# A change to a kernel

A Trainium2 kernel in Tile. Each change is traced through the code before it is run; then its result is given, and at the end why.

## The inputs

From the reference program:

~~~python
D_MODEL = 1024
BATCH = 1
SEQ = 1024
DEPTH = 1
N_HEADS = 8
HEAD_DIM = 64
ATT_WIDTH = N_HEADS * HEAD_DIM
PATTERNS = ((128, 1), (512, 4), (2048, 16))
SSM_GROUPS = 16
SSM_GROUP_CH = 16
SSM_WIDTH = SSM_GROUPS * SSM_GROUP_CH
SSM_STATE = 64
D_FF = 2048
CONV_W = 3
IN_WIDTH = 3 * ATT_WIDTH + SSM_WIDTH + 2 * D_MODEL
EPS = 1e-6
NEG_INF = -1e30
kernel_name = "gated_dilated_attn_s5_hybrid_block"
_drawn_inputs = setup_inputs
def setup_inputs(seed: int = 0) -> dict:
    key = jax.random.key(seed)
    ks = jax.random.split(key, 32)
    f32 = jnp.float32
    L, D, G, N, C = DEPTH, D_MODEL, SSM_GROUPS, SSM_STATE, SSM_GROUP_CH
    nrm = lambda k, shape, sc: jax.random.normal(k, shape, f32) * sc
    inp = {}
    inp["x"] = nrm(ks[0], (BATCH, SEQ, D), 1.0)
    inp["c"] = nrm(ks[1], (BATCH, D), 1.0)
    inp["w_ada"] = nrm(ks[2], (L, D, 6 * D), 0.5 * D ** -0.5)
    inp["b_ada"] = nrm(ks[3], (L, 6 * D), 0.02)
    inp["g_mix"] = 1.0 + nrm(ks[4], (L, D), 0.02)
    inp["w_in"] = nrm(ks[5], (L, D, IN_WIDTH), D ** -0.5)
    inp["b_gate"] = nrm(ks[6], (L, 2 * D), 0.02)
    inp["a_re"] = -0.5 + nrm(ks[7], (L, G, N), 0.01)
    inp["a_im"] = jnp.pi * jnp.arange(N, dtype=f32)[None, None, :] + nrm(ks[8], (L, G, N), 0.01)
    inp["log_dt"] = jax.random.uniform(ks[9], (L, G), f32, math.log(1e-3), math.log(1e-1))
    inp["b_re"] = nrm(ks[10], (L, G, N, C), (2 * C) ** -0.5)
    inp["b_im"] = nrm(ks[11], (L, G, N, C), (2 * C) ** -0.5)
    inp["c_re"] = nrm(ks[12], (L, G, C, N), (2 * N) ** -0.5)
    inp["c_im"] = nrm(ks[13], (L, G, C, N), (2 * N) ** -0.5)
    inp["d_skip"] = nrm(ks[14], (L, SSM_WIDTH), 1.0)
    inp["w_glu"] = nrm(ks[15], (L, SSM_WIDTH, SSM_WIDTH), SSM_WIDTH ** -0.5)
    inp["b_glu"] = nrm(ks[16], (L, SSM_WIDTH), 0.02)
    inp["w_proj_att"] = nrm(ks[17], (L, ATT_WIDTH, D), ATT_WIDTH ** -0.5)
    inp["w_proj_ssm"] = nrm(ks[18], (L, SSM_WIDTH, D), SSM_WIDTH ** -0.5)
    inp["w_out"] = nrm(ks[19], (L, D, D), D ** -0.5)
    inp["g_ffn"] = 1.0 + nrm(ks[20], (L, D), 0.02)
    inp["w_up"] = nrm(ks[21], (L, D, 2 * D_FF), D ** -0.5)
    inp["w_conv"] = nrm(ks[22], (L, CONV_W, D_FF), CONV_W ** -0.5)
    inp["b_conv"] = nrm(ks[23], (L, D_FF), 0.02)
    inp["w_down"] = nrm(ks[24], (L, D_FF, D), D_FF ** -0.5)
    inp["g_final"] = 1.0 + nrm(ks[25], (D,), 0.02)
    return inp
def setup_inputs(seed=0):
    import zlib
    import numpy as np
    out = dict(_drawn_inputs(seed))
    spreads = {}
    factors = {'b_ada': 3.139,
     'g_mix': 8.0,
     'b_gate': 8.0,
     'a_re': 64.0,
     'a_im': 64.0,
     'log_dt': 64.0,
     'b_re': 64.0,
     'b_im': 64.0,
     'c_re': 64.0,
     'c_im': 64.0,
     'b_glu': 30.879,
     'g_ffn': 8.0,
     'b_conv': 23.106,
     'g_final': 7.808}
    for name, (base, spread) in spreads.items():
        noise = np.random.default_rng([zlib.crc32(name.encode()), seed]).standard_normal(out[name].shape)
        drawn = base * np.exp(spread * noise) if base else spread * noise
        out[name] = __import__('jax').numpy.asarray(drawn.astype(out[name].dtype))
    for name, factor in factors.items():
        out[name] = (out[name] * factor).astype(out[name].dtype)
    return out
~~~

## The kernel

This version passes the check below. Parts that the changes do not touch are left out, as marked.

~~~python
import math
from contextlib import ExitStack
import numpy as np
import concourse.bass as bass
import concourse.tile as tile
from concourse import mybir
from concourse.masks import make_identity
F32 = mybir.dt.float32
R32 = mybir.dt.float32r
AF = mybir.ActivationFunctionType
OP = mybir.AluOpType
PSUM = bass.MemoryType.PSUM
P = 128
D = 1024
S = 1024
KT = D // P
HF = 512
NH = 8
HD = 64
G = 16
NS = 64
C = 16
T = 8
J = S // T
DFF = 2048
FT = DFF // P
EPS = 1e-6
BIG = 1e30
C_BADA, C_GMIX, C_GFFN, C_GFIN, C_BGATE, C_BGLU, C_BCONV, C_WCONV = 0, 48, 56, 64, 72, 88, 90, 106
NCOL = 154
TWO_PI = 2.0 * math.pi
# ... lines 32 to 34 left out
MAGIC = 1.5 * 2.0 ** 23
PI_IN = 3.1415925
class Weights:
    def __init__(self, b, items):
        self.b, self.items = b, items
        self.raw, self.done, self.nl, self.ns = {}, {}, 0, 0
        self.deep = False
        self.wide = len(items)
    def _load_to(self, n):
# ... lines 44 to 50 stand in the diff
            b.nc.sync.dma_start(t[:, :cols], ap)
            self.raw[self.nl] = t
            self.nl += 1
    def _split_to(self, n):
        b, nc = self.b, self.b.nc
        while self.ns < min(n, len(self.items)):
# ... lines 57 to 65 stand in the diff
            nc.scalar.activation(w[:, 0, :cols], raw[:, :cols], AF.Copy)
            nc.gpsimd.tensor_sub(w[:, 1, :cols], raw[:, :cols], w[:, 0, :cols].bitcast(F32))
            self.done[self.ns] = w
            self.ns += 1
            self._load_to(self.ns + (2 if self.deep else 1))
    def get(self, i):
        self._split_to(i + 1)
        return self.done.pop(i)
    def prefetch(self, n):
        self._split_to(n)
class Builder:
    def __init__(self, tc, I, O):
        self.tc, self.nc, self.I, self.O = tc, tc.nc, I, O
        self.clock = 0.0
        self.bg = []
    def unit(self, us):
        self.clock += us
        for t in list(self.bg):
            while t in self.bg and t[1] <= self.clock:
                try:
                    t[1] = self.clock + next(t[0])
                except StopIteration:
                    self.bg.remove(t)
    def spawn(self, gen, delay=0.0):
        self.bg.append([gen, self.clock + delay])
    def drain(self):
        while self.bg:
            for t in list(self.bg):
                try:
                    next(t[0])
                except StopIteration:
                    self.bg.remove(t)
    def ps(self, tag):
        return self.psum.tile([P, HF], F32, name="ps_" + tag, tag=tag, bufs={"mm": 2, "s": 2, "t": 2, "o": 2}[tag])
    def A(self, shape, dt, name="pgA"):
        return self.pgA.tile(shape, dt, name=name, tag="A")
    def B(self, shape, dt, name="pgB"):
        return self.pgB.tile(shape, dt, name=name, tag="B")
    def tp(self, dt=F32, shape=None):
        return self.tpp.tile(shape or [P, HF], dt, name="tp", tag="tp")
    def mm3(self, ps, wh, wl, xh, xl, first, last):
        nc = self.nc
        nc.tensor.matmul(ps, wh, xh, start=first, stop=False)
        nc.tensor.matmul(ps, wh, xl, start=False, stop=False)
        nc.tensor.matmul(ps, wl, xh, start=False, stop=last)
    def group(self, ps, w, kt, X, hf, c0=0):
        for k in range(kt):
            xh, xl = X(k, hf)
            self.mm3(ps, w[:, 0, c0 + k * P:c0 + (k + 1) * P], w[:, 1, c0 + k * P:c0 + (k + 1) * P],
                     xh, xl, k == 0, k == kt - 1)
            yield 0.65
    def run(self, gen):
        for us in gen:
            self.unit(us)
def body(tc, I, O, dbg=None):
    b = Builder(tc, I, O)
    nc = tc.nc
    with ExitStack() as ctx:
        ctx.enter_context(tc.manual_schedule())
        cst = ctx.enter_context(tc.tile_pool(name="cst", bufs=1))
        b.whl = ctx.enter_context(tc.tile_pool(name="whl", bufs=2))
        b.pgA = ctx.enter_context(tc.tile_pool(name="pgA", bufs=17))
        b.pgB = ctx.enter_context(tc.tile_pool(name="pgB", bufs=6))
        b.raw = ctx.enter_context(tc.tile_pool(name="raw", bufs=1))
        b.psum = ctx.enter_context(tc.tile_pool(name="psum", bufs=1, space=PSUM))
        b.dram = ctx.enter_context(tc.tile_pool(name="dram", bufs=1, space=bass.MemoryType.DRAM))
# ... lines 132 to 140 stand in the diff
        pg1 = p1.enter_context(tc.tile_pool(name="pg1", bufs=1))
        b.tpp = p1.enter_context(tc.tile_pool(name="tp1", bufs=2))
        xs = []
        for k in range(KT):
            xt = b.B([P, S], F32, "xk") if k < 6 else pg1.tile([P, S], F32, name=f"x{k}")
            nc.sync.dma_start(xt, I["xT"][k])
            xs.append(xt)
        items = []
        for p in range(4):
            items += [(I["wq"][p], 1024), (I["wk"][p], 1024)]
# ... lines 151 to 159 stand in the diff
        for m in range(FT):
            items += [(I["wup"][m], 1024), (I["wup"][FT + m], 1024)]
        i_dn = len(items)
        for _ in range(2):
# ... lines 164 to 170 stand in the diff
        nc.vector.memset(b.nones, -1.0)
        b.epsc = cst.tile([P, 1], F32, name="epsc")
        nc.vector.memset(b.epsc, EPS)
        mod = cst.tile([P, 48], F32, name="mod")
# ... lines 175 to 184 stand in the diff
            t = b.A([P, 2, D], F32, "ada")
            wa = I["wada"]
            nc.sync.dma_start(t, bass.AP(tensor=wa.tensor, offset=wa.offset + k * P * D,
                                         ap=[[D, P], [D * D, 2], [1, D]]))
            adas.append(t)
        def load_wv(i):
            t = b.raw.tile([P, 1024], F32, name="wraw", tag="wraw") if i % 2 else \
                pg1.tile([P, 1024], F32, name="wvx", tag="wvx")
            nc.sync.dma_start(t, I["wv"][i])
            wvr.append(t)
# ... lines 195 to 199 left out
        nps = [b.ps("mm") for _ in range(2)]
# ... lines 201 to 217 left out
        def split_wv(i):
            raw = wvr[i]
# ... lines 220 to 226 left out
        for hf in range(2):
# ... lines 228 to 231 left out
        vps = [b.ps(t) for t in ("mm", "mm", "s", "s", "t", "t", "o", "o")]
# ... lines 233 to 251 left out
        p2 = ExitStack()
        pS = p2.enter_context(tc.tile_pool(name="pS", bufs=1))
        b.tpp = p2.enter_context(tc.tile_pool(name="tp2", bufs=2))
        V = [b.A([P, 8, 2, P], R32, "V") for _ in range(4)]
        W.prefetch(1)
        for t in range(0, 8, 2):
            for p in range(4):
                for e in range(2):
                    src = vps[t + e].rearrange("p (h d) -> p h d", h=8)[:, 2 * p:2 * p + 2]
                    nc.scalar.activation(V[p][:, t + e, :, 0:HD], src, AF.Copy)
                for e in range(2):
                    src = vps[t + e].rearrange("p (h d) -> p h d", h=8)[:, 2 * p:2 * p + 2]
# ... lines 264 to 266 left out
        iw = 0
        QK = {}
        def gen_qk(p):
# ... lines 270 to 277 left out
                ps = b.ps("mm")
# ... lines 279 to 288 left out
            for hf in range(2):
                ps = b.ps("mm")
                yield from b.group(ps, w, KT, U, hf)
                hs = slice(hf * HF, (hf + 1) * HF)
                nc.scalar.activation(kh[0:64, 0, hs], ps[0:64], AF.Copy)
                nc.scalar.activation(kh[64:128, 1, hs], ps[64:128], AF.Copy)
# ... lines 295 to 298 left out
        usd = [b.dram.tile([P, T, J], F32, name=f"usd{q}") for q in range(2)]
        def gen_us():
            for m in range(2):
                i = iw + 8 + m
                w = W.get(i)
                W.prefetch(i + 2)
                ur = b.B([P, T, J], F32, "usr")
                for hf in range(2):
# ... lines 307 to 313 stand in the diff
        b.spawn(s5_coefficients(nc, spar, pw, ff, AA, b.tp()[:, :96].rearrange("p (i g) -> p i g", g=8)))
        b.run(gen_qk(0))
        b.drain()
        Oat = []
        def gen_fill():
            for p in range(1, 4):
                yield from gen_qk(p)
            yield from gen_us()
            yield from gen_3a()
        iw3 = 10
        Tm = []
        def Oa(k, hf):
            return Oat[k][:, 0, hf * HF:(hf + 1) * HF], Oat[k][:, 1, hf * HF:(hf + 1) * HF]
        def gen_3a():
            for m in range(KT):
                i = iw3 + 2 * m
                wg = W.get(i)
                W.prefetch(i + 2)
# ... lines 332 to 334 left out
                for hf in range(2):
                    hs = slice(hf * HF, (hf + 1) * HF)
                    ps = b.ps("mm")
                    yield from b.group(ps, wg, KT, U, hf)
                    nc.scalar.activation(tm[:, hs], ps, AF.Sigmoid, bias=cols[:, C_BGATE + m:C_BGATE + m + 1])
                if m == 0:
                    yield None
                wp = W.get(i + 1)
                W.prefetch(i + 3)
                for hf in range(2):
                    hs = slice(hf * HF, (hf + 1) * HF)
                    ps = b.ps("s")
                    yield from b.group(ps, wp, 4, Oa, hf)
                    nc.vector.tensor_mul(tm[:, hs], ps, tm[:, hs])
        fill = gen_fill()
        attention(b, V, QK, Oat, pS, ident, mcol, fill)
        p2.close()
        if dbg == "att":
            for p in range(4):
                for q in range(2):
                    nc.sync.dma_start(O["dbg"][p, q], Oat[p][:, q].bitcast(F32))
            return
# ... lines 357 to 417 stand in the diff
        Tm.clear()
        if dbg == "merged":
            for m in range(KT):
                for q in range(2):
                    nc.sync.dma_start(O["dbg"][m, q], merged[m][:, q].bitcast(F32))
            nc.sync.dma_start(O["mod"], mod)
            return
        p5 = ctx.enter_context(tc.tile_pool(name="p5", bufs=4))
        b.tpp = ctx.enter_context(tc.tile_pool(name="tp5", bufs=4))
        b.E = lambda shape, dt, name: p5.tile(shape, dt, name=name, tag="E")
        h = []
        def load_h(m):
            ht = b.B([P, S], F32, "h") if m < 6 else b.E([P, S], F32, "h")
            nc.sync.dma_start(ht, I["xT"][m])
            h.append(ht)
        load_h(0)
        acc = b.E([P, S], F32, "acc2")
        W.deep = True
# ... lines 436 to 454 stand in the diff
                if k < KT:
                    if u2[k] is None:
                        u2[k] = b.A([P, 2, S], R32, "u2")
                    ts[k] = b.tp()
                    mod_a(nc, u2[k][:, 0, hs], h[k][:, hs], ts[k], gs2[:, k:k + 1], acc[:, hs], mod[:, 24 + k:25 + k])
                if k > 0:
                    mod_b(nc, u2[k - 1][:, 0, hs], u2[k - 1][:, 1, hs], ts[k - 1], mod[:, 23 + k:24 + k])
                yield 1.3 if hf else 3.0
        for hf in range(2):
            for m in range(KT):
                i = i_out + hf * KT + m
                w = W.get(i)
                W.prefetch(i + 2)
                if hf == 0 and m + 1 < KT:
                    load_h(m + 1)
                ps = b.ps("mm" if m % 2 else "s")
                b.run(b.group(ps, w, KT, M, hf))
                residual(ps, m, hf, 16)
            b.spawn(gen_u2(hf), 4.0)
        f = []
        edge = cst.tile([P, 4, 2], F32, name="edge")
        def X2(k, hf):
            return u2[k][:, 0, hf * HF:(hf + 1) * HF], u2[k][:, 1, hf * HF:(hf + 1) * HF]
        def conv_gate(m, hf, pa, pv):
            wc = [cols[:, C_WCONV + j * FT + m:C_WCONV + j * FT + m + 1] for j in range(3)]
            bc = cols[:, C_BCONV + m:C_BCONV + m + 1]
            c0 = b.tp()
            nc.scalar.activation(c0, pa, AF.Identity, bias=bc, scale=wc[0])
            e = edge[:, m % 4]
            if hf == 0:
                nc.scalar.activation(e, pa[:, HF - 2:HF], AF.Copy)
            for j in (1, 2):
                nc.vector.scalar_tensor_tensor(c0[:, j:], pa[:, :HF - j], wc[j], c0[:, j:], op0=OP.mult, op1=OP.add)
                if hf == 1:
                    nc.vector.scalar_tensor_tensor(c0[:, :j], e[:, 2 - j:], wc[j], c0[:, :j], op0=OP.mult, op1=OP.add)
            nc.scalar.activation(c0, c0, AF.Silu)
            nc.vector.tensor_mul(f[m // 2][:, m % 2, hf * HF:(hf + 1) * HF], pv, c0)
        def up(m, hf, wa, wv_):
            pa = b.ps("mm")
            b.run(b.group(pa, wa, KT, X2, hf))
            pv = b.ps("s")
            b.run(b.group(pv, wv_, KT, X2, hf))
            conv_gate(m, hf, pa, pv)
        f += [b.A([P, 2, S], F32, "f")]
        ws = [W.get(i_up), W.get(i_up + 1)]
        W.prefetch(i_up + 4)
        up(0, 0, *ws)
        ws += [W.get(i_up + 2), W.get(i_up + 3)]
# ... lines 503 to 508 stand in the diff
                f.append(b.A([P, 2, S], F32, "f"))
            wa = W.get(i)
            wv_ = W.get(i + 1)
            W.prefetch(i + 3)
            for hf in range(2):
                up(m, hf, wa, wv_)
# ... lines 515 to 556 stand in the diff
    nc.scalar.activation(r, ps, AF.Abs_reciprocal_sqrt, bias=b.epsc, scale=-1.0 / D)
    t = b.tp()
    nc.scalar.activation(t, r, AF.Square, scale=math.sqrt(0.5 / D))
    nc.vector.scalar_tensor_tensor(t, ps, -EPS * D, t, op0=OP.add, op1=OP.mult)
    nc.vector.scalar_tensor_tensor(r, t, 1.5, r, op0=OP.add, op1=OP.mult)
def mod_a(nc, hi, x, t, gs, r, sh):
    nc.vector.scalar_tensor_tensor(t, x, gs, r, op0=OP.mult, op1=OP.mult)
# ... lines 564 to 569 stand in the diff
def cmul(nc, orr, oi, ar, ai, br, bi, t0, t1):
    v = nc.vector
    v.tensor_mul(t0, ar, br)
    v.tensor_mul(t1, ai, bi)
    v.tensor_sub(orr, t0, t1)
    v.tensor_mul(t0, ar, bi)
    v.tensor_mul(t1, ai, br)
    v.tensor_add(oi, t0, t1)
def s5_coefficients(nc, spar, pw, ff, AA, sc):
    v, a = nc.vector, nc.scalar
    lr, li, ld = spar[:, 0], spar[:, 1], spar[:, 2]
    s = [sc[:, i] for i in range(12)]
    dt, mag, ang, kk, rr, sn, cn, t0, t1, den, nr, hh = s
    yield 3.0
    a.activation(dt, ld, AF.Exp)
# ... lines 585 to 594 left out
    a.activation(hh, rr, AF.Sin, scale=0.5)
# ... lines 596 to 617 left out
    for n in (1, 2, 4):
        t0, t1 = sc[:, 0:n], sc[:, 4:4 + n]
        bc = [pw[:, i, n:n + 1].to_broadcast([P, n, 8]) for i in range(2)]
# ... lines 621 to 629 left out
def attention(b, V, QK, Oat, pS, ident, mcol, fill):
# ... lines 631 to 659 left out
        ps = b.ps("s")
# ... lines 661 to 684 left out
    def transpose(step, g):
# ... lines 686 to 690 left out
        last = jj == j
        src = [2 * jj * P, o1 + 2 * jj * P]
# ... lines 693 to 701 left out
    def pv(g):
# ... lines 703 to 708 left out
        last = jj == j
# ... lines 710 to 731 left out
    for g in range(-lead, nb):
# ... lines 733 to 740 left out
        while fills < want:
            us = next(fill)
# ... lines 743 to 747 left out
        if g >= 0:
            pv(g)
    while fills < 10 ** 9:
        us = next(fill)
        if us is None:
            break
        b.unit(us)
class S5:
# ... lines 756 to 770 stand in the diff
        fb = [ff[:, i, :, None].to_broadcast([P, 8, C]) for i in range(2)]
        t = b.tp()
        t0 = t[:, 0:128].rearrange("p (g c) -> p g c", g=8)
        t1 = t[:, 128:256].rearrange("p (g c) -> p g c", g=8)
        cmul(nc, bb[:, 0], bb[:, 1], fb[0], fb[1], bc[:, 0], bc[:, 1], t0, t1)
        yd = [b.dram.tile([P, 8, J], F32, name=f"yd{q}") for q in range(2)]
        yield 1.5
        for q in range(2):
            gs = slice(4 * q, 4 * q + 4)
            U8 = b.B([P, 8, J], F32, "U8")
# ... lines 781 to 787 stand in the diff
                g2 = slice(4 * q + 2 * e, 4 * q + 2 * e + 2)
                pv = [pw[:, i].rearrange("p t g -> p g t")[:, g2, :, None].to_broadcast([P, 2, 9, C]) for i in range(2)]
                cv = [bc[:, 2 + i, g2, None, :].to_broadcast([P, 2, 9, C]) for i in range(2)]
                tv = [tt[:, i, :288].rearrange("p (g t c) -> p g t c", g=2, t=9) for i in range(2)]
                vo = [Vt[:, i, 2 * e:2 * e + 2].rearrange("p g t c -> p (g t c)") for i in range(2)]
                v.tensor_mul(tv[0], cv[0], pv[0])
                v.tensor_mul(tv[1], cv[1], pv[1])
                v.tensor_sub(vo[0], tt[:, 0, :288], tt[:, 1, :288])
                yield 1.5
                v.tensor_mul(tv[0], cv[0], pv[1])
                v.tensor_mul(tv[1], cv[1], pv[0])
                v.scalar_tensor_tensor(vo[1], tt[:, 0, :288], -1.0, tt[:, 1, :288], op0=OP.mult, op1=OP.subtract)
                yield 1.5
            W1T = b.B([P, 2, 4, T, C], F32, "W1T")
            pb = [pw[:, i].rearrange("p t g -> p g t")[:, gs, 0:T, None].to_broadcast([P, 4, T, C]) for i in range(2)]
            bv = [bb[:, i, gs, None, :].to_broadcast([P, 4, T, C]) for i in range(2)]
            tw = [tt[:, i].rearrange("p (g t c) -> p g t c", g=4, t=T) for i in range(2)]
# ... lines 805 to 819 left out
            L = b.B([P, 2, 4, J], F32, "L")
            for ri in range(2):
                lps = b.ps("t")
                for g in range(4):
                    for e in range(2):
                        nc.tensor.matmul(lps[64 * e:64 * e + 64, g * J:(g + 1) * J], W1[:, ri, g, 64 * e:64 * e + 64],
                                         U8[:, 2 * g + e], start=True, stop=True)
                nc.scalar.activation(L[:, ri].rearrange("p g j -> p (g j)"), lps, AF.Copy)
                yield 0.5
            Hs = b.C([C, 8, T, C], F32, "Hs")
            for hh in range(2):
                hps = b.ps("t")
                for n in range(4):
                    g = 2 * n + hh
                    rows = slice(64 * (g % 2), 64 * (g % 2) + 64)
                    for ri in range(2):
                        nc.tensor.matmul(hps[0:C, n * P:(n + 1) * P], bb[rows, ri, 4 * q + g // 2],
                                         Vt[rows, ri, g // 2, 0:T].rearrange("p t c -> p (t c)"),
                                         start=ri == 0, stop=ri == 1)
                nc.scalar.activation(Hs[:, hh::2].rearrange("p g t c -> p g (t c)"), hps[0:C].rearrange("p (g x) -> p g x", g=4),
                                     AF.Copy)
                yield 0.5
            v.tensor_add(Hs[:, :, 0], Hs[:, :, 0], dg[:, 8 * q:8 * q + 8])
            TP = b.B([P, 8, P], F32, "TP")
# ... lines 844 to 851 stand in the diff
            for l, j0, cnt in sweep:
                d = 1 << l
                dst = L[:, :, :, j0::2 * d][:, :, :, :cnt]
                src = L[:, :, :, j0 - d::2 * d][:, :, :, :cnt]
                ta = tt[:, 0, :8 * cnt].rearrange("p (r g j) -> p r g j", r=2, g=4)
                tb = tt[:, 1, :8 * cnt].rearrange("p (r g j) -> p r g j", r=2, g=4)
                are = AA[:, 0, l, gs, None].to_broadcast([P, 4, cnt])
                v.tensor_mul(ta, src, AA[:, 0, l, None, gs, None].to_broadcast([P, 2, 4, cnt]))
                v.tensor_mul(tb[:, 0], src[:, 1], AA[:, 2, l, gs, None].to_broadcast([P, 4, cnt]))
# ... lines 861 to 867 stand in the diff
                yps = b.ps("t")
                for n in range(4):
                    g = 2 * n + hh
                    rows = slice(64 * (g % 2), 64 * (g % 2) + 64)
                    nc.tensor.matmul(yps[:, n * J:(n + 1) * J], TP[:, g], U8[:, g], start=True, stop=False)
                    for ri in range(2):
                        nc.tensor.matmul(yps[:, n * J + 1:(n + 1) * J],
                                         Vt[rows, ri, g // 2, 1:T + 1].rearrange("p t c -> p (t c)"),
# ... lines 876 to 902 stand in the diff
        for m in range(2):
            pg = b.B if m == 0 else b.C
            oh = pg([P, S], R32, "zsh")
            ol = pg([P, S], R32, "zsl")
            for hf in range(2):
                ps = b.ps("mm")
                b.run(b.group(ps, w, 2, X, hf, c0=m * 256))
                sg = b.tp()
                nc.scalar.activation(sg, ps, AF.Sigmoid, bias=self.cols[:, C_BGLU + m:C_BGLU + m + 1])
                s3 = sg.rearrange("p (j t) -> p j t", t=T)
                nc.vector.tensor_mul(s3, s3, self.z[m][0].rearrange("p t j -> p j t")[:, hf * 64:(hf + 1) * 64])
                hs = slice(hf * HF, (hf + 1) * HF)
                nc.scalar.activation(oh[:, hs], sg, AF.Copy)
                nc.vector.tensor_sub(ol[:, hs], sg, oh[:, hs].bitcast(F32))
            self.zs[m, 0], self.zs[m, 1] = oh, ol
# ... lines 918 to 922 left out
def bias_table():
    p = np.arange(P)[:, None]
    d = p - np.arange(S)[None] + (S - P)
    mult = (d <= 128).astype(np.int64) + ((d % 4 == 0) & (d <= 512)) + ((d % 16 == 0) & (d <= 2048))
# ... lines 927 to 932 left out
def layout(x, c, w_ada, b_ada, g_mix, w_in, b_gate, a_re, a_im, log_dt, b_re, b_im, c_re, c_im, d_skip,
           w_glu, b_glu, w_proj_att, w_proj_ssm, w_out, g_ffn, w_up, w_conv, b_conv, w_down, g_final):
    A = np.ascontiguousarray
# ... lines 936 to 956 left out
    ld = np.broadcast_to(log_dt[0][:, None], (G, NS))
# ... lines 958 to 960 left out
    a["sbc"] = A(np.stack([sb(b_re[0]), sb(b_im[0]), sc(c_re[0]), sc(c_im[0])], axis=1))
# ... lines 962 to 964 left out
def kernel(**inputs):
# ... lines 966 to 969 left out
    I = {k: nc.dram_tensor("in_" + k, v.shape, mybir.dt.from_np(v.dtype), kind="ExternalInput").ap()
         for k, v in arrays.items()}
    O = {"outT": nc.dram_tensor("outT", (KT, P, S), F32, kind="ExternalOutput").ap()}
# ... lines 973 to 977 left out
~~~

## The check

Each version is built for the chip and then run in the instruction-level simulator with its race detector on. The run must end, and the outputs must be finite and agree with the reference within bounds. A version can fail by a data race, a semaphore race, a deadlock, NaN or inf, wrong values, a read of memory that it has not written, or a refusal by the build. The simulator fills memory that was never written with NaN and refuses most reads of bytes that still belong to an earlier tile. Tile gives a tile its slot at its first write; tiles of one tag take their slots in the order in which the code first writes them, while other ready work may be reordered; a deadlock over slots is found when the kernel is built.

## Change 1, to the kernel above

~~~diff
--- before.py
+++ after.py
@@ -44,7 +44,9 @@
         b = self.b
         while self.nl < min(n, len(self.items)):
             ap, cols = self.items[self.nl]
-            if self.deep and self.nl % 2:
+            if cols <= 256:
+                t = b.wsm.tile([P, 256], F32, name="wrsm", tag="wrsm")
+            elif self.deep and self.nl % 2:
                 t = b.E([P, 1024], F32, "wraw2")
             else:
                 t = b.raw.tile([P, 1024], F32, name="wraw", tag="wraw")
@@ -57,9 +59,9 @@
             self._load_to(self.ns + 1)
             cols = self.items[self.ns][1]
             raw = self.raw.pop(self.ns)
-            if cols <= 256:
+            if cols <= 256 and self.ns < self.small - 2:
                 w = b.wsm.tile([P, 2, 256], R32, name="wsm", tag="wsm")
-            elif self.deep and (self.ns % 3 == 2 or self.wide + 2 <= self.ns < self.wide + 4):
+            elif self.ns >= self.small and ((self.ns - self.small) % 3 == 0 or self.wide + 2 <= self.ns < self.wide + 4):
                 w = b.A([P, 2, 1024], R32, "whA")
             else:
                 w = b.whl.tile([P, 2, 1024], R32, name="whl", tag="whl")
@@ -132,9 +134,7 @@
         cols = cst.tile([P, NCOL], F32, name="cols")
         nc.sync.dma_start(cols, I["cols"])
         b.cols = cols
-        cpage = b.A([P, 2, 1024], F32, "cpage")
-        crow = I["c"]
-        nc.sync.dma_start(cpage[:, 0], bass.AP(tensor=crow.tensor, offset=crow.offset, ap=[[0, P], [1, D]]))
+        cpage = load_c(b)
         spar = cst.tile([P, 3, 8], F32, name="spar")
         nc.sync.dma_start(spar, I["spar"])
         p1 = ExitStack()
@@ -151,9 +151,10 @@
         items += [(I["wus"][m], 1024) for m in range(2)]
         for m in range(KT):
             items += [(I["wga"][m], 1024), (I["wpa"][m], 512)]
-        items += [(I["wglu"], 512)]
-        for m in range(KT):
-            items += [(I["wgs"][m], 1024), (I["wps"][m], 256)]
+        merge_order = "g0 g1 g2 glu p0 g3 p1 g4 p2 g5 p3 g6 p4 g7 p5 p6 p7".split()
+        for it in merge_order:
+            m = int(it[1]) if it != "glu" else 0
+            items += [{"g": (I["wgs"][m], 1024), "p": (I["wps"][m], 256)}[it[0]] if it != "glu" else (I["wglu"], 512)]
         i_out = len(items)
         items += [(I["wout"][m], 1024) for _ in range(2) for m in range(KT)]
         i_up = len(items)
@@ -164,7 +165,7 @@
             for m in range(KT):
                 items += [(I["wdn"][m][:, :1024], 1024), (I["wdn"][m][:, 1024:], 1024)]
         W = Weights(b, items)
-        W.wide = i_up
+        W.wide, W.small = i_up, i_out
         ident = cst.tile([P, P], F32, name="ident")
         make_identity(nc, ident)
         b.nones = cst.tile([P, P], F32, name="nones")
@@ -175,10 +176,7 @@
         gs1 = cst.tile([P, KT], F32, name="gs1")
         gs2 = cst.tile([P, KT], F32, name="gs2")
         mcol = cst.tile([P, 16, 4], F32, name="mcol")
-        sig = cpage[:, 1]
-        nc.scalar.activation(sig, cpage[:, 0], AF.Sigmoid)
-        nc.vector.tensor_mul(sig, sig, cpage[:, 0])
-        csil = sig
+        csil = silu_of(b, cpage)
         rr = pg1.tile([P, S], F32, name="rr")
         adas, wvr = [], []
         def load_ada(k):
@@ -307,7 +305,7 @@
                     ps = b.ps("mm")
                     yield from b.group(ps, w, KT, U, hf)
                     nc.scalar.activation(ur[:, :, hf * 64:(hf + 1) * 64], ps.rearrange("p (j t) -> p t j", t=T), AF.Copy)
-                nc.gpsimd.dma_start(usd[m], ur)
+                nc.scalar.dma_start(usd[m], ur)
         pw = cst.tile([P, 2, 9, 8], F32, name="pw")
         ff = cst.tile([P, 2, 8], F32, name="ff")
         AA = cst.tile([P, 3, 7, 8], F32, name="AA")
@@ -357,61 +355,94 @@
         p3 = ExitStack()
         pC = p3.enter_context(tc.tile_pool(name="pC", bufs=3))
         pC1 = p3.enter_context(tc.tile_pool(name="pC1", bufs=1))
-        b.tpp = p3.enter_context(tc.tile_pool(name="tp3", bufs=3))
+        b.tpp = p3.enter_context(tc.tile_pool(name="tp3", bufs=2))
         b.wsm = p3.enter_context(tc.tile_pool(name="wsm", bufs=1))
         b.C = lambda shape, dt, name: pC.tile(shape, dt, name=name, tag="C")
         zs = {}
         s5 = S5(b, I, pw, ff, AA, ident, usd, pC1, zs, cols)
         b.spawn(s5.chain())
         b.run(fill)
-        b.drain()
         Oat = None
         iw = iw3 + 2 * KT
-        w = W.get(iw)
-        W.prefetch(iw + 2)
-        s5.glu(w)
-        iw += 1
-        cs = b.B([P, 2, 512], F32, "cs")
-        csl = cs.rearrange("p a b -> p (a b)")
-        nc.sync.dma_start(csl, bass.AP(tensor=crow.tensor, offset=crow.offset, ap=[[0, P], [1, D]]))
-        for hf in range(2):
-            t = b.tp()
-            nc.scalar.activation(t, cs[:, hf], AF.Sigmoid)
-            nc.vector.tensor_mul(cs[:, hf], cs[:, hf], t)
-        def ada_tiles(js):
-            for j in js:
-                a = b.B([P, D], F32, "adaB")
-                nc.sync.dma_start(a, I["wada"][j * P:(j + 1) * P])
-                ada_dot(nc, mod, j, a, csl)
-        order = list(range(16, 24)) + list(range(32, 40)) + list(range(24, 32)) + list(range(40, 48))
-        merged = []
-        for m in range(KT):
-            i = iw + 2 * m
-            wg = W.get(i)
-            W.prefetch(i + 3)
-            mt = b.A([P, 2, S], R32, "merged")
-            sgs = []
+        merged, sgs = [], {}
+        def gate_ssm(m, wg):
+            if m < KT - 1:
+                merged.append(b.A([P, 2, S], R32, "merged"))
+                sig = merged[m][:, 1].bitcast(F32)
+            else:
+                sig = b.C([P, S], F32, "sig")
+            sgs[m] = sig
             for hf in range(2):
                 ps = b.ps("mm")
                 b.run(b.group(ps, wg, KT, U, hf))
-                sg = b.tp()
-                nc.scalar.activation(sg, ps, AF.Sigmoid, bias=cols[:, C_BGATE + KT + m:C_BGATE + KT + m + 1])
-                sgs.append(sg)
-            wp = W.get(i + 1)
-            W.prefetch(i + 3)
+                nc.scalar.activation(sig[:, hf * HF:(hf + 1) * HF], ps, AF.Sigmoid,
+                                     bias=cols[:, C_BGATE + KT + m:C_BGATE + KT + m + 1])
+        def Z(k, hf):
+            return zs[k, 0][:, hf * HF:(hf + 1) * HF], zs[k, 1][:, hf * HF:(hf + 1) * HF]
+        def proj_ssm(m, wp):
+            if m == KT - 1:
+                merged.append(b.A([P, 2, S], R32, "merged"))
+            mt = merged[m]
             for hf in range(2):
                 hs = slice(hf * HF, (hf + 1) * HF)
                 ps = b.ps("s")
-                b.run(b.group(ps, wp, 2, lambda k, h: (zs[k, 0][:, h * HF:(h + 1) * HF], zs[k, 1][:, h * HF:(h + 1) * HF]), hf))
-                sg = sgs[hf]
-                nc.vector.tensor_mul(sg, ps, sg)
-                nc.vector.tensor_add(sg, sg, Tm[m // 2][:, m % 2, hs])
-                nc.scalar.activation(mt[:, 0, hs], sg, AF.Copy)
-                nc.gpsimd.tensor_sub(mt[:, 1, hs], sg, mt[:, 0, hs].bitcast(F32))
-            merged.append(mt)
-            ada_tiles(order[4 * m:4 * m + 4])
-        nc.vector.tensor_add(mod[:, 16:48], mod[:, 16:48], cols[:, C_BADA + 16:C_BADA + 48])
+                b.run(b.group(ps, wp, 2, Z, hf))
+                t = b.tp()
+                nc.vector.tensor_mul(t, ps, sgs[m][:, hs])
+                nc.vector.tensor_add(t, t, Tm[m // 2][:, m % 2, hs])
+                nc.scalar.activation(mt[:, 0, hs], t, AF.Copy)
+                nc.gpsimd.tensor_sub(mt[:, 1, hs], t, mt[:, 0, hs].bitcast(F32))
+        def gen_ada():
+            order = list(range(16, 24)) + list(range(32, 40))
+            ld = []
+            for n in range(len(order) + 2):
+                if n < len(order):
+                    ld.append(b.B([P, D], F32, "adaB"))
+                    nc.scalar.dma_start(ld[n], I["wada"][order[n] * P:(order[n] + 1) * P])
+                yield 2.0
+                if n >= 2:
+                    ada_dot(nc, mod, order[n - 2], ld[n - 2], csl)
+                yield 2.0
+        for n, it in enumerate(merge_order):
+            w = W.get(iw + n)
+            if it == "glu":
+                b.drain()
+                W.prefetch(iw + n + 2)
+                s5.glu(w)
+                W.prefetch(iw + n + 3)
+                csl = silu_c(b)
+                b.spawn(gen_ada())
+            elif it[0] == "g":
+                nx = [k for k in range(n + 1, len(merge_order)) if merge_order[k][0] == "g"]
+                W.prefetch(iw + (nx[0] + 1 if nx else n + 3))
+                gate_ssm(int(it[1]), w)
+            else:
+                W.prefetch(iw + n + 2 + (n >= len(merge_order) - 3))
+                proj_ssm(int(it[1]), w)
+                W.prefetch(iw + n + 2)
+        b.drain()
+        def add_bias(j0, j1):
+            nc.vector.tensor_add(mod[:, j0:j1], mod[:, j0:j1], cols[:, C_BADA + j0:C_BADA + j1])
+        add_bias(16, 24)
+        add_bias(32, 40)
         nc.vector.scalar_tensor_tensor(gs2, mod[:, 32:40], 1.0, cols[:, C_GFFN:C_GFFN + KT], op0=OP.add, op1=OP.mult)
+        def gen_ada2(j0, pace):
+            c2 = silu_c(b)
+            yield pace
+            ld = []
+            for n in range(6):
+                if n < 4:
+                    ld.append(b.A([P, 2, D], F32, "ada2"))
+                    wa = I["wada"]
+                    nc.sync.dma_start(ld[n], bass.AP(tensor=wa.tensor, offset=wa.offset + (j0 + 2 * n) * P * D,
+                                                     ap=[[D, P], [P * D, 2], [1, D]]))
+                if n >= 2:
+                    for q in range(2):
+                        ada_dot(nc, mod, j0 + 2 * (n - 2) + q, ld[n - 2][:, q], c2)
+                        yield pace / 2
+                else:
+                    yield pace
+            add_bias(j0, j0 + 8)
         p3.close()
         zs.clear()
         u.clear()
@@ -436,19 +467,24 @@
         u2 = [None] * KT
         def M(k, hf):
             return merged[k][:, 0, hf * HF:(hf + 1) * HF], merged[k][:, 1, hf * HF:(hf + 1) * HF]
+        last = {}
+        b.spawn(gen_ada2(24, 6.0), 6.0)
         def residual(ps, m, hf, gate):
             hs = slice(hf * HF, (hf + 1) * HF)
             nc.vector.scalar_tensor_tensor(h[m][:, hs], ps, mod[:, gate + m:gate + m + 1], h[m][:, hs],
                                            op0=OP.mult, op1=OP.add)
             if m == 0:
                 nc.scalar.activation(acc[:, hs], h[m][:, hs], AF.Square)
-            else:
+            elif m < KT - 1:
                 sq = b.tp()
                 nc.scalar.activation(sq, h[m][:, hs], AF.Square)
                 nc.gpsimd.tensor_add(acc[:, hs], sq, acc[:, hs])
+            else:
+                last[hf] = b.tp()
+                nc.scalar.activation(last[hf], h[m][:, hs], AF.Square)
         def gen_u2(hf):
             hs = slice(hf * HF, (hf + 1) * HF)
-            rms_of(b, acc[:, hs])
+            rms_of(b, acc[:, hs], last[hf])
             yield 0.5
             ts = {}
             for k in range(KT + 1):
@@ -503,6 +539,7 @@
         up(1, 0, *ws[2:])
         for m in range(2):
             up(m, 1, ws[2 * m], ws[2 * m + 1])
+        b.spawn(gen_ada2(40, 12.0), 12.0)
         for m in range(2, FT):
             i = i_up + 2 * m
             if m % 2 == 0:
@@ -515,42 +552,58 @@
             W.prefetch(i + 4)
         b.drain()
         u2 = None
+        fs = {}
+        def split_f(hf, k):
+            if k % 2 == 0:
+                fs[hf, k // 2] = b.A([P, 2, 2, HF], R32, "fs")
+            d = fs[hf, k // 2][:, k % 2]
+            src = f[k // 2][:, k % 2, hf * HF:(hf + 1) * HF]
+            nc.scalar.activation(d[:, 0], src, AF.Copy)
+            nc.vector.tensor_sub(d[:, 1], src, d[:, 0].bitcast(F32))
+        for k in range(3):
+            split_f(0, k)
         for hf in range(2):
-            hs = slice(hf * HF, (hf + 1) * HF)
-            fs = []
-            for k in range(FT):
-                if k % 2 == 0:
-                    fs.append(b.A([P, 2, 2, HF], R32, "fs"))
-                d = fs[k // 2][:, k % 2]
-                nc.scalar.activation(d[:, 0], f[k // 2][:, k % 2, hs], AF.Copy)
-                nc.vector.tensor_sub(d[:, 1], f[k // 2][:, k % 2, hs], d[:, 0].bitcast(F32))
             for m in range(KT):
                 ps = b.ps("mm" if m % 2 else "s")
                 for q in range(2):
                     i = i_dn + hf * 2 * KT + 2 * m + q
                     w = W.get(i)
                     W.prefetch(i + 2)
-                    for k in range(8):
-                        d = fs[4 * q + k // 2][:, k % 2]
-                        b.mm3(ps, w[:, 0, k * P:(k + 1) * P], w[:, 1, k * P:(k + 1) * P], d[:, 0], d[:, 1],
-                              q == 0 and k == 0, q == 1 and k == 7)
+                    for k in range(8 * q, 8 * q + 8):
+                        if hf == 0 and m == 0 and k + 3 < FT:
+                            split_f(0, k + 3)
+                        if hf == 0 and m == KT - 1 and k >= 2:
+                            split_f(1, k - 2)
+                        d = fs[hf, k // 2][:, k % 2]
+                        kk = (k % 8) * P
+                        b.mm3(ps, w[:, 0, kk:kk + P], w[:, 1, kk:kk + P], d[:, 0], d[:, 1], k == 0, k == FT - 1)
                         b.unit(0.65)
+                if hf == 0 and m == KT - 1:
+                    split_f(1, FT - 2)
+                    split_f(1, FT - 1)
                 residual(ps, m, hf, 40)
-            b.spawn(final(b, h, acc, hf, cols, O))
+                if m < KT - 1:
+                    hs = slice(hf * HF, (hf + 1) * HF)
+                    nc.scalar.activation(h[m][:, hs], h[m][:, hs], AF.Copy, scale=cols[:, C_GFIN + m:C_GFIN + m + 1])
+            b.spawn(final(b, h, acc, last[hf], hf, cols, O), 3.0)
         b.drain()
-def final(b, h, acc, hf, cols, O):
+def final(b, h, acc, last, hf, cols, O):
     nc = b.nc
     hs = slice(hf * HF, (hf + 1) * HF)
-    rms_of(b, acc[:, hs])
+    rms_of(b, acc[:, hs], last)
     yield 0.5
-    for m in range(KT):
-        nc.vector.scalar_tensor_tensor(h[m][:, hs], h[m][:, hs], cols[:, C_GFIN + m:C_GFIN + m + 1], acc[:, hs],
-                                       op0=OP.mult, op1=OP.mult)
+    for m in (7, 0, 1, 2, 3, 4, 5, 6):
+        if m == KT - 1:
+            nc.vector.scalar_tensor_tensor(h[m][:, hs], h[m][:, hs], cols[:, C_GFIN + m:C_GFIN + m + 1], acc[:, hs],
+                                           op0=OP.mult, op1=OP.mult)
+        else:
+            (nc.gpsimd if m % 3 == 0 else nc.vector).tensor_mul(h[m][:, hs], h[m][:, hs], acc[:, hs])
         nc.sync.dma_start(O["outT"][m][:, hs], h[m][:, hs])
         yield 0.5
-def rms_of(b, acc):
+def rms_of(b, acc, last):
     ps = b.ps("o")
-    b.nc.tensor.matmul(ps, b.nones, acc, start=True, stop=True)
+    b.nc.tensor.matmul(ps, b.nones, acc, start=True, stop=False)
+    b.nc.tensor.matmul(ps, b.nones, last, start=False, stop=True)
     rsqrt_of(b, acc, ps)
 def rsqrt_of(b, r, ps):
     nc = b.nc
@@ -564,6 +617,17 @@
     nc.scalar.activation(hi, t, AF.Identity, bias=sh)
 def mod_b(nc, hi, lo, t, sh):
     nc.vector.scalar_tensor_tensor(lo, t, sh, hi.bitcast(F32), op0=OP.add, op1=OP.subtract)
+def load_c(b):
+    page = b.A([P, 2, D], F32, "cpage")
+    c = b.I["c"]
+    b.nc.sync.dma_start(page[:, 0], bass.AP(tensor=c.tensor, offset=c.offset, ap=[[0, P], [1, D]]))
+    return page
+def silu_of(b, page):
+    b.nc.scalar.activation(page[:, 1], page[:, 0], AF.Sigmoid)
+    b.nc.vector.tensor_mul(page[:, 1], page[:, 1], page[:, 0])
+    return page[:, 1]
+def silu_c(b):
+    return silu_of(b, load_c(b))
 def ada_dot(nc, mod, j, a, csil):
     nc.vector.tensor_tensor_reduce(out=a, in0=a, in1=csil, op0=OP.mult, op1=OP.add, scale=1.0, scalar=0.0,
                                    accum_out=mod[:, j:j + 1])
@@ -756,15 +820,15 @@
     def __init__(self, b, I, pw, ff, AA, ident, usd, pool, zs, cols):
         self.b, self.I, self.pw, self.ff, self.AA, self.ident, self.usd = b, I, pw, ff, AA, ident, usd
         self.pool, self.zs, self.cols = pool, zs, cols
-        self.z = {}
+        self.z, self.yd = {}, {}
     def chain(self):
         b, nc, I = self.b, self.b.nc, self.I
         v = nc.vector
         pw, ff, AA = self.pw, self.ff, self.AA
         bc = self.pool.tile([P, 4, 8, C], F32, name="bcraw")
-        nc.gpsimd.dma_start(bc, I["sbc"])
+        nc.scalar.dma_start(bc, I["sbc"])
         dsk = self.pool.tile([C, G], F32, name="dsk")
-        nc.gpsimd.dma_start(dsk, I["dsk"])
+        nc.scalar.dma_start(dsk, I["dsk"])
         bb = self.pool.tile([P, 2, 8, C], F32, name="bb")
         dg = self.pool.tile([C, G, C], F32, name="dg")
         v.tensor_mul(dg, self.ident[0:C, None, 0:C].to_broadcast([C, G, C]), dsk[:, :, None].to_broadcast([C, G, C]))
@@ -781,7 +845,9 @@
             for t in range(T):
                 src = self.usd[q][:, t].rearrange("(g c) j -> c g j", c=C)
                 bl = T - 1 - t
-                nc.gpsimd.dma_start(U8[bl * C:(bl + 1) * C], src)
+                nc.scalar.dma_start(U8[bl * C:(bl + 1) * C], src)
+                if t % 2:
+                    yield 1.5
             Vt = b.A([P, 2, 4, 9, C], F32, "Vt")
             tt = b.C([P, 2, HF], F32, "tt")
             for e in range(2):
@@ -844,8 +910,10 @@
             nc.gpsimd.memset(TP, 0.0)
             for t in range(T):
                 bl = T - 1 - t
-                nc.gpsimd.dma_start(TP[bl * C:(bl + 1) * C, :, t * C:P],
+                nc.scalar.dma_start(TP[bl * C:(bl + 1) * C, :, t * C:P],
                                     Hs[:, :, 0:T - t].rearrange("p g t c -> p g (t c)"))
+                if t % 2:
+                    yield 1.0
             levels = [(l, (1 << (l + 1)) - 1) for l in range(7)]
             sweep = [(l, (2 << l) - 1, J // (2 << l)) for l in range(7)]
             sweep += [(l, (3 << l) - 1, J // (2 << l) - 1) for l in range(5, -1, -1)]
@@ -861,7 +929,7 @@
                 v.tensor_mul(tb[:, 1], src[:, 0], AA[:, 1, l, gs, None].to_broadcast([P, 4, cnt]))
                 v.tensor_add(dst, dst, ta)
                 v.tensor_add(dst, dst, tb)
-                yield 1.3 if cnt > 8 else 0.7
+                yield 1.1 if cnt > 8 else 0.6
             yield 2.0
             Y8 = b.B([P, 8, J], F32, "Y8")
             for hh in range(2):
@@ -876,27 +944,37 @@
                                          L[rows, ri, g // 2, 0:J - 1], start=False, stop=ri == 1)
                 nc.scalar.activation(Y8[:, hh::2], yps.rearrange("p (g j) -> p g j", g=4), AF.Copy)
                 yield 0.5
-            nc.gpsimd.dma_start(yd[q], Y8)
-            yb = b.B([P, T, J], F32, "yb")
-            for g in range(8):
-                nc.gpsimd.dma_start(yb[g * C:(g + 1) * C], yd[q][:, g].rearrange("(t c) j -> c t j", c=C))
-            yield 6.0
-            ybf = yb.rearrange("p t j -> p (t j)")
-            z = b.C([P, T, J], F32, "z")
-            zf = z.rearrange("p t j -> p (t j)")
-            w = b.B([P, S], F32, "gw")
-            v.tensor_mul(w, ybf, ybf)
-            v.tensor_scalar(w, w, 0.044715, 1.0, op0=OP.mult, op1=OP.add)
-            v.tensor_mul(w, w, ybf)
-            nc.scalar.activation(w, w, AF.Sigmoid, scale=2.0 * math.sqrt(2.0 / math.pi))
-            v.tensor_mul(zf, ybf, w)
-            zh = b.B([P, S], R32, "zh")
-            zl = b.B([P, S], R32, "zl")
-            zt = z.rearrange("p t j -> p j t")
-            nc.scalar.activation(zh.rearrange("p (j t) -> p j t", t=T), zt, AF.Copy)
-            v.tensor_sub(zl.rearrange("p (j t) -> p j t", t=T), zt, zh.rearrange("p (j t) -> p j t", t=T).bitcast(F32))
-            self.z[q] = (z, zh, zl)
-            yield 2.0
+            nc.scalar.dma_start(yd[q], Y8)
+            self.yd[q] = yd[q]
+            if q == 0:
+                b.spawn(self.gelu(0), 3.0)
+        yield 3.0
+        yield from self.gelu(1)
+    def gelu(self, q):
+        b, nc = self.b, self.b.nc
+        v = nc.vector
+        yb = b.B([P, T, J], F32, "yb")
+        for g in range(8):
+            nc.scalar.dma_start(yb[g * C:(g + 1) * C], self.yd[q][:, g].rearrange("(t c) j -> c t j", c=C))
+            if g % 2:
+                yield 1.0
+        yield 6.0
+        ybf = yb.rearrange("p t j -> p (t j)")
+        z = b.C([P, T, J], F32, "z")
+        zf = z.rearrange("p t j -> p (t j)")
+        w = b.B([P, S], F32, "gw")
+        v.tensor_mul(w, ybf, ybf)
+        v.tensor_scalar(w, w, 0.044715, 1.0, op0=OP.mult, op1=OP.add)
+        v.tensor_mul(w, w, ybf)
+        nc.scalar.activation(w, w, AF.Sigmoid, scale=2.0 * math.sqrt(2.0 / math.pi))
+        v.tensor_mul(zf, ybf, w)
+        zh = b.B([P, S], R32, "zh")
+        zl = b.B([P, S], R32, "zl")
+        zt = z.rearrange("p t j -> p j t")
+        nc.scalar.activation(zh.rearrange("p (j t) -> p j t", t=T), zt, AF.Copy)
+        v.tensor_sub(zl.rearrange("p (j t) -> p j t", t=T), zt, zh.rearrange("p (j t) -> p j t", t=T).bitcast(F32))
+        self.z[q] = (z, zh, zl)
+        yield 2.0
     def glu(self, w):
         b, nc = self.b, self.b.nc
         X = lambda k, hf: (self.z[k][1][:, hf * HF:(hf + 1) * HF], self.z[k][2][:, hf * HF:(hf + 1) * HF])
~~~

### Trace

1. The hunks, in order.
- Loader: items of 256 columns or fewer get a raw tile in `b.wsm` (tag `wrsm`). The split goes to `wsm` only for `self.ns < self.small - 2`, and `whA` now applies from `self.small`.
- `load_c`, `silu_of` and `silu_c`: the `c` page is an A tile.
- `merge_order` reorders the weight items, with `W.small = i_out`.
- DMAs move from `nc.gpsimd` to `nc.scalar` in `gen_us` and S5, with more yields.
- Merge block: `tp3` goes to 2 bufs. `gate_ssm` holds its sigmoid in `merged[m][:, 1]`, or in a C tile for m = 7. `gen_ada` does columns 16..23 and 32..39.
- `gen_ada2` does columns 24..31 and 40..47 in the background, with A tiles `cpage` and `ada2`.
- `residual`, `rms_of` and `final`: the last square stays in a `tp` tile and enters as a second matmul.
- Down projection: `split_f` is interleaved, and `g_final` is folded in early.
- S5: `gelu` becomes its own generator, spawned for q = 0.

2. Does the new item order agree with the gets? The list has 17 entries, and the loop does `W.get(iw + n)` for n = 0..16 over the same list. Entry 3 is `glu` with 512 columns, so it goes to `whl`. `small` is `iw + 17`, so p6 (15) and p7 (16) go to `whl` and p0..p5 to `wsm`. The indices agree.

3. Is there a stall over `whl` (2 slots)? At n = 0 the prefetch reaches g1, at n = 1 g2. At n = 2, `nx[0]` is 5, so glu, p0 and g3 are split before `gate_ssm(2)` is emitted. g3 needs g2's slot. The g2 matmuls need two `mm` banks, which g1's sigmoids have already freed, so they can run without the g3 split. At n = 13 the prefetch reaches p6, which takes g6's finished slot. At n = 15 it reaches wout0, a `whA` tile, after U's last use at g7. `wsm` has one slot; each small item is split after the previous one has been used. No cycle here.

4. B and C slots in S5. `gelu(0)` runs beside q = 1: U8, yb, gw, zh, zl and W1T make six B tiles, and yb and gw retire before later ones need room. In C, z0 and two temporaries fill three, and z1 takes one temporary's slot. In `glu`, m = 1 takes the other temporary's slot and then z0's, which was last read at m = 0. The sigmoid page of m = 7 takes z1's. These fit on the printed lines.

5. A slots in the merge. The tiles of u and Tm are created on unseen lines; taking them as 8 and 4 pages of A, there are 12 plus merged. `csl = silu_c(b)` adds one, live until the last `ada_dot`. At g5: merged 6, u 8, Tm 3, csl 1 make 18 against 17 slots. The p3 adds free Tm[1]; p3's weight is already split and its banks are free, so g5's sigmoid gets a slot.
At g6: 7 + 8 + 2 + 1 = 18. Tm[2] retires only after p5, u after g7, and csl after `gen_ada`. g7 needs `mm` banks held by g6. `gen_ada` needs only ACT-issued DMAs, VectorE work and B slots, so csl retires if ready work may pass the waiting sigmoid; in strict queue order it would not. Reordering of ready work is allowed, so this is a possible deadlock, not a certain one.

6. `rms_of` now runs two matmuls into one `o` bank, the first with `start=True` and the second with `start=False`. The Trainium skill says a matmul without the clearing flag adds where the bit is set; the first sets every column, so the sum is right. m = 0..6 accumulate in `acc` and m = 7 is in `last[hf]`. `tp5` has 4 bufs, and `last[0]` is read soon after its spawn.

7. `gen_ada2(24, 6.0)` is spawned with delay 6.0 and computes `mod[:, 24:32]`. Nothing drains it before `gen_u2` reads these columns as the shift. Is `add_bias(24, 32)` emitted before the first read? Let the clock be 0 at the spawn; every unit then is 0.65.
- First step at 6.5 (c2), next due 12.5.
- n = 0 at 13.0, n = 1 at 19.5.
- n = 2 at 26.0 (column 24) and 29.25 (25).
- n = 3 at 32.5 and 35.75; n = 4 at 39.0 and 42.25.
- n = 5 at 45.5 (30) and 48.75 (31).
- The yield after 48.75 is due at 51.75, so `add_bias` is emitted at 52.0.

8. The reader's clock. The hf = 0 loop has 8 groups of 8 units, so it ends at 41.6. `b.spawn(gen_u2(hf), 4.0)` is due at 45.6 and runs at 46.15 (`rms_of`). `yield 0.5` makes k = 0 run at 46.8. With `yield 3.0` for hf = 0, k = 1 runs at 50.05 and k = 2 at 53.3.
So `mod_a(... mod[:, 24 + k:25 + k])` for k = 0 is emitted at 46.8, before the bias at 52.0. `mod_b` for k = 0 is emitted at 50.05, also before it. Dependencies follow the order of the code, so both read the plain dot product; the bias add only waits behind them.

9. Size. Tile 0 of u2, first half, lacks `b_ada` in both hi and lo. For k = 1, hi lacks the bias, but `mod_b` at 53.3 uses the biased column, so lo restores it except for the dropped low-by-low product. From k = 2 on, both are biased. The missing term has a spread of about 0.02 × 3.139 = 0.063 over 128 channels and 512 positions. After `w_up` it is about 0.02 on values near 9, some thousandths of the output. The kernel's three-product fp32 splitting suggests a much tighter bound, though the bound itself is not printed.

10. Remaining places. `gen_ada2(40, 12.0)` is followed by `b.drain()` before the residual reads columns 40..47. `split_f(0, k + 3)` keeps three ahead. `split_f(1, ...)` covers k = 0..15 by the end of m = 7. m < 7 are scaled by `g_final` after their squares are taken, and m = 7 with it in `final` at the end; the order is sound. `nc.gpsimd.tensor_mul` has SBUF operands only.

11. Weighing. The missing bias is fixed by the emission order and occurs on every schedule; its values are finite. The shortage of A at g6 could stop the build if the order were strict, but reordering opens it. The forecast is wrong values from u2 tile 0 in the first half, with a slot deadlock as the second possibility.

Verdict before the run: it gives wrong values (chance of passing: 14 in 100).

### Result

The version deadlocked.

~~~text
DeadlockException: Deadlock detected!
Tile wrsm_4902 (needed by I-4903, InstDMACopy from kernel.py::53) is waiting for a slot of tag 'wrsm' (without tag= or offset=, a tile's tag is its name) of pool 'wsm' (bufs=1); all of that tag's slots are held by wrsm_4812.
Tile merged_4814 (needed by I-4843, InstActivation from kernel.py::378) is waiting for a slot of tag 'A' of pool 'pgA' (bufs=17); all of that tag's slots are held by Tm_3668, Tm_3962, cpage_4493, merged_4251, merged_4320, merged_4378, merged_4533, merged_4625, merged_4720, u_194, u_232, u_267, u_307, u_340, u_376, u_409, u_445.
Tile ps_mm_4910 (needed by I-4911, InstMatmult from kernel.py::110) is waiting for a slot of tag 'mm' of pool 'psum' (bufs=2); all of that tag's slots are held by ps_mm_4815, ps_mm_4844.
If the tiles on a line above must be live at the same time, raise bufs= for their tag or give some of them another tag.
  line 1051, in kernel: with tile.TileContext(nc) as tc:
~~~

## Trying a fix

Step 5 found it: `merged_4814` (m = 6) is the eighteenth A page, and `cpage_4493`, `csl`'s page, waits for dots whose `adaB` loads are queued behind its sigmoid. `wrsm_4902` and `ps_mm_4910` follow. Moving `csl` to B frees one page. Steps 7 and 8's late bias is mended too.

~~~diff
--- before.py
+++ after.py
@@ -411,5 +411,12 @@
                 s5.glu(w)
                 W.prefetch(iw + n + 3)
-                csl = silu_c(b)
+                crow = I["c"]
+                csl = b.B([P, D], F32, "cs")
+                nc.sync.dma_start(csl, bass.AP(tensor=crow.tensor, offset=crow.offset, ap=[[0, P], [1, D]]))
+                for hf in range(2):
+                    hs = slice(hf * HF, (hf + 1) * HF)
+                    t = b.tp()
+                    nc.scalar.activation(t, csl[:, hs], AF.Sigmoid)
+                    nc.vector.tensor_mul(csl[:, hs], csl[:, hs], t)
                 b.spawn(gen_ada())
             elif it[0] == "g":
@@ -469,5 +476,5 @@
             return merged[k][:, 0, hf * HF:(hf + 1) * HF], merged[k][:, 1, hf * HF:(hf + 1) * HF]
         last = {}
-        b.spawn(gen_ada2(24, 6.0), 6.0)
+        b.spawn(gen_ada2(24, 4.0), 6.0)
         def residual(ps, m, hf, gate):
             hs = slice(hf * HF, (hf + 1) * HF)
~~~

At g6, A holds 8 u, 2 Tm and 7 merged pages: 17. B holds `zsh`, `zsl`, `cs` and three `adaB`: 6, each recycled after an earlier dot. With pace 4.0 the bias add comes at clock 38.35, before the first read at 46.8. That second fault would otherwise show as wrong values. The risk is exact slot counts with no spare page, and a later shortage that the first one hid. Chance of passing: 77 in 100.

The patched version was refused by the build.

~~~text
DOES NOT COMPILE: [INTERNAL_ERROR] [NCC_INLA001] Unhandled exception with message: === BIR verification failed ===
Reason: Instruction output is consumed by FP32r matmult I-5091 but is not rounded to FP32r
Instruction: I-4288
Opcode: Activation
Instruction Source: (Activation: I-4288)Source Kernel "kernel:"File "kernel.py",line 378
Output index: 0
Argument AP:
Access Pattern: [[2048,128],[1,512]]
Offset: 1024
Memory Location: {merged_4251}@SB<0,143040>(128x8192)#Internal DebugInfo: <merged_4251||[128, 2, 1024]>
[cut]
~~~

### A second try, on top of the first

The slot deadlock no longer shows; a fault it hid does. The message, cut at the end, names I-4288, an Activation at line 378 with output at offset 1024 of `merged_4251`: `gate_ssm`'s sigmoid into `merged[m][:, 1].bitcast(F32)`. `M` later feeds that page to FP32r matmuls such as I-5091. `proj_ssm` overwrites the sigmoid first, but the build asks this writer of the page to round too. The change set this off by parking the sigmoid there; m = 0..6 share it. Dropping the bitcast would round the gate itself, so the sigmoid needs an F32 tile of its own. Three gates are live at most. One A page holds two, if each merged page is taken only in `proj_ssm`. Single pages would make 18 live at p3 and at p4, against 17 slots.

~~~diff
--- before.py
+++ after.py
@@ -367,10 +367,7 @@
         merged, sgs = [], {}
         def gate_ssm(m, wg):
-            if m < KT - 1:
-                merged.append(b.A([P, 2, S], R32, "merged"))
-                sig = merged[m][:, 1].bitcast(F32)
-            else:
-                sig = b.C([P, S], F32, "sig")
-            sgs[m] = sig
+            if m % 2 == 0:
+                sgs[m // 2] = b.A([P, 2, S], F32, "sig")
+            sig = sgs[m // 2][:, m % 2]
             for hf in range(2):
                 ps = b.ps("mm")
@@ -381,6 +378,5 @@
             return zs[k, 0][:, hf * HF:(hf + 1) * HF], zs[k, 1][:, hf * HF:(hf + 1) * HF]
         def proj_ssm(m, wp):
-            if m == KT - 1:
-                merged.append(b.A([P, 2, S], R32, "merged"))
+            merged.append(b.A([P, 2, S], R32, "merged"))
             mt = merged[m]
             for hf in range(2):
@@ -389,5 +385,5 @@
                 b.run(b.group(ps, wp, 2, Z, hf))
                 t = b.tp()
-                nc.vector.tensor_mul(t, ps, sgs[m][:, hs])
+                nc.vector.tensor_mul(t, ps, sgs[m // 2][:, m % 2, hs])
                 nc.vector.tensor_add(t, t, Tm[m // 2][:, m % 2, hs])
                 nc.scalar.activation(mt[:, 0, hs], t, AF.Copy)
~~~

Every remaining printed write to a merged page has an R32 output, so the refusal should go. A peaks at 17: at p3, 8 u, 3 Tm, 4 merged and 2 sigmoid pages; at p4, 8, 2, 5 and 2. At p5 the u pages are finished. The g7 gate shares the page of g6 and takes no C tile. The risk is that peak without a spare page, and value faults not yet reached by any run. Chance of passing: 82 in 100.

The patched version passed the check.

The patched version passes the simulator check but was not run on a chip. The run confirms that both refusals are gone, and the patch cures the slot shortage and the unrounded write. It gives up parking the sigmoid in the merged page. The new pace, 4.0, was not tested alone, so the bias fault stays unproven. The first try's clock of 38.35 is that of the last dot, column 31; the yield after it puts the bias add at 40.95, still before the first read at 46.8. Draining `gen_ada2` before `gen_u2` would also order that read. The `adaB` loads wait behind the sigmoid; the dots, VectorE work, wait on those loads.

## Why change 1 failed

The build's message gives the rule: when all of its tag's slots are held, a first write waits until one is released, so at least one release must be possible without work behind that write. Before the change, `cs` was a B tile and each gate was followed at once by its projection.

The second refusal gives another: an activation's output to a page that an FP32r matmul reads must be rounded to FP32r, even where it is overwritten first, as here. Before, the sigmoids sat in F32 `tp` tiles.

On a chip. The build stops while the instructions are being ordered, so no program exists and nothing reaches a chip.

The trace in hindsight. Step 5 had the count right at g6 but wrote "Reordering of ready work is allowed, so this is a possible deadlock, not a certain one". It let `gen_ada`'s ACT-issued loads pass the waiting sigmoid. The printed `ctx.enter_context(tc.manual_schedule())` was not weighed; it likely means code order on each engine. Its g5 reasoning holds even in code order: p3's matmuls and VectorE adds need no ACT work after the sigmoid.

Step 11 then ranked this fault second, although a build deadlock precedes any output value.

Step 1 noted that `gate_ssm` keeps its sigmoid in `merged[m][:, 1]`, but no step asked whether an F32 write may go into a page that an FP32r matmul reads. The build refused it once the deadlock was gone.

Steps 7 and 8 hold on a recount (46.8 against 52.0). No run showed the early read of `mod[:, 24:32]` as wrong values; the patched version emits the bias add at 40.95, before it.

To carry over. When a change takes output pages earlier and adds a long-lived page to the same tag, count live slots at each first write. Where the count exceeds `bufs`, accept it only if enough releases to cover the excess can run without work that waits, directly or through another engine, on the waiting instruction. Before parking an F32 value in a page that an FP32r matmul reads, check that each write to that page is rounded.
